# A change to a kernel

A Trainium2 kernel in Tile for eight cores. Each change is traced through the code before it is run; then its result is given, and at the end why.

## The inputs

From the reference program:

~~~python
D_MODEL = 1024
BATCH = 1
SEQ = 256
DEPTH = 2
GRID_W = 64
CTX_LEN = 256
RET_HEADS = 4
RET_DK = 128
RET_DV = 256
RET_CHUNK = 128
RET_GAMMA_EXP0 = 5
NA_HEADS = 8
NA_DH = 64
NA_KH_MAX = 8
NA_KW = 16
FOU_GROUPS = 4
FOU_DG = 128
N_BRANCH = 3
D_FF = 2816
ROPE_BASE = 10000.0
LN_EPS = 1e-6
RET_QK_W = RET_HEADS * RET_DK
RET_V_W = RET_HEADS * RET_DV
NA_W = NA_HEADS * NA_DH
FOU_W = FOU_GROUPS * FOU_DG
SPLIT_SIZES = (RET_QK_W, RET_QK_W, RET_V_W, RET_V_W, NA_W, NA_W, NA_W, FOU_W, N_BRANCH * D_MODEL)
SPLIT_POINTS = tuple(sum(SPLIT_SIZES[:i + 1]) for i in range(len(SPLIT_SIZES) - 1))
D_IN = sum(SPLIT_SIZES)
DEEPNORM_ALPHA = (2 * DEPTH) ** 0.25
DEEPNORM_BETA = (8 * DEPTH) ** -0.25
kernel_name = 'hybrid_retention_natten_fnet_prefix_trunk'
~~~

The reference program's inputs, by name, type and shape, before any split over the cores:

~~~text
x: bfloat16 [1, 256, 1024]
c: bfloat16 [1, 1024]
ctx: bfloat16 [1, 256, 1024]
c_ctx: bfloat16 [1024]
ada_w: bfloat16 [2, 1024, 9216]
ada_b: bfloat16 [2, 9216]
ln_w: bfloat16 [2, 3, 1024]
ln_b: bfloat16 [2, 3, 1024]
ffa_w1: bfloat16 [2, 1024, 2816]
ffa_w3: bfloat16 [2, 1024, 2816]
ffa_w2: bfloat16 [2, 2816, 1024]
mix_w_in: bfloat16 [2, 1024, 8192]
ret_decay_logit: bfloat16 [2, 2, 4]
ret_gn_w: bfloat16 [2, 1024]
ret_gn_b: bfloat16 [2, 1024]
ret_w_out: bfloat16 [2, 1024, 1024]
na_rpb: bfloat16 [2, 8, 15, 31]
na_w_out: bfloat16 [2, 512, 1024]
fou_w_out: bfloat16 [2, 512, 1024]
mix_w_o: bfloat16 [2, 1024, 1024]
ffb_w1: bfloat16 [2, 1024, 2816]
ffb_w3: bfloat16 [2, 1024, 2816]
ffb_w2: bfloat16 [2, 2816, 1024]
~~~

## The kernel

This version passes the check below. Parts that the changes do not touch are left out, as marked.

~~~python
import numpy as np
import ml_dtypes
from concourse import mybir
import concourse.bass as bass
bf = mybir.dt.bfloat16
f32 = mybir.dt.float32
i32 = mybir.dt.int32
ALU = mybir.AluOpType
ACTF = mybir.ActivationFunctionType
G = [list(range(8))]
C8 = ("core_a", "core_b", "hbm")
ALPHA = float(4 ** 0.25)
# ... lines 13 to 34 left out
def _tables():
# ... lines 36 to 38 left out
    rot = np.zeros((128, 128))
# ... lines 40 to 58 left out
    for qt in range(2):
        for pp in range(128):
# ... lines 61 to 71 left out
def kernel(tc, ins, outs):
    nc = tc.nc
    V, S, PE, GP, SY = nc.vector, nc.scalar, nc.tensor, nc.gpsimd, nc.sync
    T = {k: nc.inline_tensor(v, name="tb_" + k) for k, v in _tables().items()}
    pid = SY.partition_id()
    from contextlib import ExitStack
    es = ExitStack()
    with es:
        cst = es.enter_context(tc.sbuf_pool(name="cst", bufs=1))
        wp = es.enter_context(tc.sbuf_pool(name="wp", bufs=2))
        ap = es.enter_context(tc.sbuf_pool(name="ap", bufs=2))
        sp = es.enter_context(tc.sbuf_pool(name="sp", bufs=2))
        pm = es.enter_context(tc.psum_pool(name="pm", bufs=3))
# ... lines 85 to 90 stand in the diff
            return f"{s}{cnt[0]}"
        def ptile(shape, dt=f32):
            return pm.tile(shape, dt, tag="mm", name=nm("mm"))
        def stile(shape, dt, tag, bufs=None):
            if bufs:
                return sp.tile(shape, dt, tag=tag, name=nm(tag), bufs=bufs)
            return sp.tile(shape, dt, tag=tag, name=nm(tag))
        cv = cst.tile([128, 2], bf, name="cv")
        S.dma_start(out=cv[:, 0:1], in_=ins["c"].rearrange("a p -> p a"))
        S.dma_start(out=cv[:, 1:2], in_=ins["c_ctx"].rearrange("(p a) -> p a", a=1))
        tb = cst.tile([128, NTB], bf, name="tb")
        ident = tb[:, 0:128]
        S.dma_start(out=ident, in_=T["all"][:, 0:128])
        pkb = cst.tile([72, 2, 128], bf, name="pkb")
        S.dma_start(out=pkb[:], in_=ins["ada_b"].rearrange("l (m p) -> m l p", p=128))
# ... lines 106 to 118 left out
        def load_ada(l, q):
            t = wp.tile([128, 3072], bf, tag="ada", name=nm("ada"), bufs=2)
            for e in range(2):
                bulk(t[:, e * 1536 : e * 1536 + 1536], ins["ada_w"][l, :, 3072 * q + e * 1536 : 3072 * q + e * 1536 + 1536])
            ada[l, q] = t
        def load_ffn(w1, w3, w2, l):
            a = wp.tile([128, 8, 352], bf, tag="w1", name=nm("w1"), bufs=2)
            for e in range(2):
                bulk(a[:, 4 * e : 4 * e + 4], ins[w1][l, 512 * e : 512 * e + 512].rearrange("(k p) c -> p k c", p=128))
            b = wp.tile([128, 8, 352], bf, tag="w3", name=nm("w3"), bufs=2)
            for e in range(2):
                bulk(b[:, 4 * e : 4 * e + 4], ins[w3][l, 512 * e : 512 * e + 512].rearrange("(k p) c -> p k c", p=128))
            c = wp.tile([128, 3, 1024], bf, tag="w2", name=nm("w2"), bufs=2)
            for e in range(2):
                bulk(c[:, e, :], ins[w2][l, 128 * e : 128 * e + 128])
            bulk(c[0:96, 2, :], ins[w2][l, 256:352])
            return a, b, c
        NW = 1344
        O_RQ, O_RK, O_RG, O_G, O_NQ, O_V = 0, 128, 256, 384, 768, 896
        def load_mix(l):
            t = wp.tile([128, 8, NW], bf, tag="win", name=nm("win"), bufs=1)
            src = ins["mix_w_in"][l]
# ... lines 141 to 154 left out
            wr = wp.tile([128, 8, 128], bf, tag="wr", name=nm("wr"))
            bulk(wr[:], ins["ret_w_out"][l].rearrange("(k p) c -> p k c", p=128))
            wn = wp.tile([128, 8, 128], bf, tag="wn", name=nm("wn"))
            bulk(wn[0:64], ins["na_w_out"][l].rearrange("(k p) c -> p k c", p=64))
            bulk(wn[64:128], ins["fou_w_out"][l].rearrange("(k p) c -> p k c", p=64))
            wo = wp.tile([128, 1024], bf, tag="wo", name=nm("wo"))
# ... lines 161 to 164 left out
        for st, nme in ((0, "x"), (1, "ctx")):
# ... lines 166 to 168 left out
        Wa0 = load_ffn("ffa_w1", "ffa_w3", "ffa_w2", 0)
        bulk(xrow[1][:], ins["ctx"][0].rearrange("(a p) d -> p a d", p=128))
        xo = cst.tile([64, 1024], bf, name="xo")
        for st, nme in ((0, "x"), (1, "ctx")):
# ... lines 173 to 175 left out
        S.dma_start(out=pk[0:48, :], in_=ins["ln_w"].rearrange("l j (t p) -> (l j t) p", p=128))
        S.dma_start(out=pk[48:96, :], in_=ins["ln_b"].rearrange("l j (t p) -> (l j t) p", p=128))
        S.dma_start(out=pk[96:98, :], in_=ins["ret_gn_w"][:, :])
        S.dma_start(out=pk[98:100, :], in_=ins["ret_gn_b"][:, :])
        lg = cst.tile([1, 4], bf, name="lg")
        S.dma_start(out=lg[:], in_=ins["ret_decay_logit"].rearrange("l d h -> h (l d)"))
        bulk(tb[:, 128:NTB], T["all"][:, 128:NTB])
        dftd = cst.tile([128, 128], bf, name="dftd")
        SY.dma_start(out=dftd[:], in_=T["dftd"][:, bass.ds(pid % 2, 1), :].rearrange("p a b -> p (a b)"))
        rot = tb[:, 128:256]
        cs = tb[:, 256:768].rearrange("p (a b) -> p a b", a=2)
        dftn = tb[:, 768:1792].rearrange("p (a b) -> p a b", a=2)
# ... lines 188 to 193 left out
        idf = cst.tile([128, 128], f32, name="idf")
# ... lines 195 to 203 left out
        S.activation(cf[:], cv[:], ACTF.Tanh, scale=0.5)
        cf2 = cst.tile([128, 2], f32, name="cf2")
        V.scalar_tensor_tensor(cf2[:], cf[:], 1.0, cv[:], ALU.add, ALU.mult)
        cb = cst.tile([128, 4], bf, name="cb")
        V.tensor_scalar(cb[:, 0:2], cf2[:], 0.5, None, ALU.mult)
        V.scalar_tensor_tensor(cb[:, 2:4], cf2[:], 0.5, cb[:, 0:2], ALU.mult, ALU.subtract)
        pkT = cst.tile([128, 104], f32, name="pkT")
        abT = cst.tile([128, 2, 72], f32, name="abT")
        def load_ab():
            pt2 = pl.tile([128, 2, 72], bf, tag="pl", name=nm("pl"))
            for l in range(2):
                PE.transpose(pt2[:, l, :], pkb[:, l, :], ident[0:72, 0:72])
            V.tensor_copy(abT[:], pt2[:])
        def load_params():
            pt = pl.tile([128, 104], bf, tag="pl", name=nm("pl"))
            PE.transpose(pt[:, 0:100], pk[0:100, :], ident[0:100, 0:100])
            V.tensor_copy(pkT[:, 0:100], pt[:, 0:100])
        def lnw(l, j):
            return pkT[:, (l * 3 + j) * 8 : (l * 3 + j) * 8 + 8]
# ... lines 223 to 233 stand in the diff
            V.tensor_tensor(mp[:].rearrange("p (b v) -> p b v", v=2), pc[:], ps[:, :, 2:4], ALU.add)
            rc = stile([128, 8, n], f32, "mr", 1)
            with tc.collective(replica_groups=G, shared_outs=[rc[:]], sems=1, stream="m") as cc:
# ... lines 237 to 242 stand in the diff
            V.tensor_tensor(mv, mv, abT[:, l, j0 * 8 : j1 * 8].unsqueeze(2).to_broadcast([128, n // 2, 2]), ALU.add)
            for j in range(j0, j1):
                q = mods[l][:, j]
                if j % 3 == 1:
# ... lines 247 to 252 stand in the diff
            return v.unsqueeze(1).to_broadcast([128, 8, w])
        IS_D = 1.0 / 1024.0
        LNC = {}
        def prep_ln():
            w, b = pkT[:, 0:48], pkT[:, 48:96]
            C = cst.tile([128, 48, 8], bf, name="lnc")
# ... lines 259 to 261 left out
            V.scalar_tensor_tensor(C[:, :, 2], w, 2 * IS_D, w, ALU.mult, ALU.mult)
            V.scalar_tensor_tensor(C[:, :, 3], w, 2 * IS_D, b, ALU.mult, ALU.mult)
            V.scalar_tensor_tensor(C[:, :, 5], w, IS_D, w, ALU.mult, ALU.mult)
            V.tensor_scalar(C[:, :, 6], b, IS_D, None, ALU.mult)
            V.scalar_tensor_tensor(C[:, :, 7], b, IS_D, b, ALU.mult, ALU.mult)
            ps = pl.tile([128, 384], f32, tag="pl", name=nm("pl"))
            PE.matmul(ps[0:32, :], onesb[:], C[:].rearrange("p a c -> p (a c)"), start=True, stop=True)
            Q = cst.tile([32, 6, 8], f32, name="lnq")
            V.tensor_reduce(Q[:], ps[0:32, :].rearrange("p (a t c) -> p a c t", a=6, t=8), mybir.AxisListType.X, ALU.add)
            K = cst.tile([32, 6, 6], f32, name="lnk")
            V.tensor_copy(K[:, :, 0], Q[:, :, 1])
# ... lines 273 to 276 left out
            sq = stile([32, 6], f32, "lsq", 1)
            V.tensor_tensor(sq[:], Q[:, :, 6], Q[:, :, 6], ALU.mult)
# ... lines 279 to 292 stand in the diff
                sc, sh = mods[nxt[0]][:, 3 * nxt[1] + 1], mods[nxt[0]][:, 3 * nxt[1]]
                GP.tensor_tensor(c[:, :, :, 0], sc, bw, ALU.mult)
                GP.tensor_tensor(c[:, :, :, 1], sc, bb, ALU.mult)
                GP.tensor_copy(c[:, :, :, 2], sc)
# ... lines 297 to 309 stand in the diff
            S.activation(zz[:, :, 1, :], z, ACTF.Square)
            return zz
        CF = []
        for st in range(2):
            t = cst.tile([32, 4, 6], f32, name=f"cf{st}")
            V.memset(t[:], 0.0)
# ... lines 316 to 321 stand in the diff
                (r,) = cc.sems
                inc = cc.remote_dma_broadcast_einops(h[:], mine[:], remote_sem=r, repeat="R p k n -> S p k R n")
                cc.wait_inc(r, inc, acquire=[h[:]])
            return h
        def first_norm(st):
# ... lines 327 to 343 left out
            for q in range(2):
                pt = ptile([128, 4, 256], bf)
# ... lines 346 to 350 left out
        def first_h(st, pts):
            h = ap.tile([128, 8, 8, 32], bf, tag=f"h{st}", name=nm("h"), bufs=1)
            for t in range(8):
                o = h[:, t].rearrange("p r n -> p (r n)")
                i = pts[t // 4][:, t % 4, :]
                a, b = mods[0][:, 1, t, st : st + 1], mods[0][:, 0, t, st : st + 1]
                if t % 2:
                    S.activation(o, i, ACTF.Identity, scale=a, bias=b)
                else:
                    V.tensor_scalar(o, i, a, b, ALU.mult, ALU.add)
            return h
        def resid0(st, s):
            u = stile([128, 256], f32, f"u{st}", 1)
            V.tensor_scalar(u[:].rearrange("p (a b) -> p a b", a=8), s, ALPHA, None, ALU.mult)
            ps = pz.tile([128, 256], f32, tag=f"z{st}", name=nm("pz"))
            PE.matmul(ps[:], idf[:], u[:], start=True, stop=False)
# ... lines 367 to 383 stand in the diff
            zz = rowsum(z)
# ... lines 385 to 392 stand in the diff
                PE.matmul(pt[0:32, 0:4], zz[:, t, 0, :], C[:, t, 0:4], start=(t == 0), stop=(t == 7))
# ... lines 394 to 399 stand in the diff
            V.scalar_tensor_tensor(v[:], sm[:, 0:1], sm[:, 0:1], sm[:, 4:5], ALU.mult, ALU.subtract, reverse1=True)
            GP.tensor_tensor(cf[:, 2, 4:5], v[:], mhalf[0:32, 0:1], ALU.pow)
            r0 = cf[:, 2, 4:5]
            if nxt is not None:
                uaq = stile([32, 3], f32, "uaq")
                V.scalar_tensor_tensor(uaq[:], K[:, 0:3], sm[:, 0:1], sm[:, 1:4], ALU.mult, ALU.add)
                pp = stile([32, 4], f32, "ppq")
# ... lines 407 to 411 left out
                V.tensor_scalar(v2[:, 0:1], pp[:, 3:4], r0, K[:, 5:6], ALU.mult, ALU.add)
                GP.tensor_tensor(cf[:, 1, 1:2], v2[:, 0:1], mhalf[0:32, 0:1], ALU.pow)
                V.scalar_tensor_tensor(v2[:, 1:2], uaq[:, 0:1], r0, K[:, 3:4], ALU.mult, ALU.add)
            V.tensor_tensor(cf[:, 3, 4:5], r0, sm[:, 0:1], ALU.mult)
            h = None
            if nxt is not None:
# ... lines 418 to 424 stand in the diff
                a = stile([128, 8, 32], f32, "ma", 1)
                V.tensor_tensor(a[:], z, P[:, :, 0:32], ALU.mult)
# ... lines 427 to 439 stand in the diff
            P = ptile([128, 8, 32])
            for t in range(8):
# ... lines 442 to 451 stand in the diff
            src = ap.tile([128, 8, 8, 32], bf, tag=f"src{st}", name=nm("src"), bufs=1)
            for t2 in range(4):
                ps = py.tile([128, 2, 256], f32, tag="py", name=nm("py"))
                for q in range(2):
                    t = t2 * 2 + q
                    for k in range(nk):
                        PE.matmul(ps[:, q, :], lhs(k, t), rhs(k), start=(k == 0), stop=(k == nk - 1))
                for q in range(2):
                    t = t2 * 2 + q
                    o = src[:, :, t, :]
                    i = ps[:, q, :].rearrange("p (s n) -> p s n", s=8)
                    g = gate[:, t : t + 1]
                    if t % 4 != 3:
# ... lines 465 to 470 stand in the diff
            gt = stile([128, 3, 256], bf, f"g{st}", 1)
            for m in range(3):
                mw = 128 if m < 2 else 96
                ps = ptile([128, 2, 256])
                for wi, w in ((0, w1), (1, w3)):
                    for k in range(8):
                        PE.matmul(ps[0:mw, wi, :], w[:, k, m * 128 : m * 128 + mw], h[:, k].rearrange("p r n -> p (r n)"), start=(k == 0), stop=(k == 7))
                th = stile([128, 256], f32, "th", 2)
                S.activation(th[0:mw], ps[0:mw, 0, :], ACTF.Tanh, scale=0.5)
# ... lines 480 to 494 stand in the diff
        def prep_masks():
            ps = pl.tile([128, 4], f32, tag="pl", name=nm("pl"))
            PE.matmul(ps[:], one1[:], lg[:], start=True, stop=True)
            lgv = cst.tile([128, 4], f32, name="lgv")
            V.tensor_copy(lgv[:], ps[:])
            ab = cst.tile([128, 4], f32, name="lab")
            S.activation(ab[:], lgv[:], ACTF.Abs)
            ex = cst.tile([128, 4], f32, name="lex")
            S.activation(ex[:], ab[:], ACTF.Exp, scale=-1.0)
            ln = cst.tile([128, 4], f32, name="lln")
# ... lines 505 to 529 left out
        def prep_bias():
            rt = cst.tile([14, 128], bf, name="rpbt")
            V.memset(rt[:], 0.0)
            for l in range(2):
                S.dma_start(out=rt[7 * l : 7 * l + 7, 48:79], in_=ins["na_rpb"][l, 0, 4:11, :])
            scr0 = nc.dram_tensor("rpb_scr0", [14, 128], bf)
            scr = nc.dram_tensor("rpb_scr", [14, 64, 128], bf)
            SY.dma_start(out=scr0[:, :], in_=rt[:])
            SY.dma_start(out=scr[:, :, :], in_=scr0[:, :].unsqueeze(1).to_broadcast([14, 64, 128]))
            base = scr[:, :, :]
            for l in range(2):
                bt = wp.tile([128, 2, 256], bf, tag="braw", name=nm("braw"))
                for r in range(4):
                    off = (7 * l + 3 - r) * 64 * 128 + 63
                    src = bass.AP(base.tensor, off, [[127, 64], [64 * 128, 4], [1, 64]])
                    SY.dma_start(
                        out=bt[64 * (r % 2) : 64 * (r % 2) + 64, r // 2, :].rearrange("p (i c) -> p i c", i=4),
                        in_=src,
                    )
# ... lines 549 to 555 stand in the diff
                for k in range(8):
                    PE.matmul(ps, lv(o, k), h[:, k].rearrange("p r n -> p (r n)"), start=(k == 0), stop=(k == 7))
            key = f"{st}"
            kr = ap.tile([128, 2, 256], f32, tag="qk" + key, name=nm("qk"), bufs=1)
            ps = ptile([128, 2, 256])
            if full:
                mm(O_RQ, ps[:, 0, :])
            mm(O_RK, ps[:, 1, :])
            if full:
# ... lines 565 to 578 stand in the diff
                ps = ptile([128, 448])
                for k in range(8):
                    PE.matmul(ps[:, 0:vw], h[:, k, 4 * nt : 4 * nt + 4].rearrange("p r n -> p (r n)"), win[:, k, O_V : O_V + vw], start=(k == 0), stop=(k == 7))
                if nt == 0:
# ... lines 583 to 588 stand in the diff
            mm(O_NQ, ps[:])
            V.tensor_copy(nqk[:, 1, :], ps[64:128, :])
# ... lines 591 to 597 stand in the diff
                S.activation(th[:], ps[:], ACTF.Tanh, scale=0.5)
# ... lines 599 to 613 stand in the diff
                ps = ptile([128, 2, 256])
                for mt in range(2):
                    PE.matmul(ps[:, mt, :], Q["qk"][:, 1, mt * 128 : mt * 128 + 128], R["qk"][:, 0, :], start=True, stop=True)
# ... lines 617 to 622 stand in the diff
                i = 0
                for at, v in ats:
                    for mt in range(2):
                        PE.matmul(po[:, nt, :], at[:, mt, nt * 128 : nt * 128 + 128], v[:, mt, 0:256], start=(i == 0), stop=(i == nmm - 1))
# ... lines 627 to 631 left out
            for nt in range(2):
                V.bn_aggr(mv[:, nt, :], bs[:, nt, :])
            ve = stile([128, 2], f32, "ve")
            V.tensor_scalar(ve[:], mv[:, :, 1], EPS, None, ALU.add)
            gr = stile([128, 2], f32, "gr")
            GP.tensor_tensor(gr[:], ve[:], mhalf[:], ALU.pow)
# ... lines 638 to 781 stand in the diff
        fr = stile([32, 1024], bf, "pT", 1)
        V.tensor_copy(fr[:], pt[:].rearrange("p a b -> p (a b)"))
        fo = wp.tile([32, 8, 1024], bf, tag="win", name="fo", bufs=1)
        with tc.collective(replica_groups=G, shared_outs=[fo[:]], sems=1, stream="h0") as cc:
            (r,) = cc.sems
            inc = cc.remote_dma_broadcast_einops(fo[:], fr[:], remote_sem=r, repeat="R p f -> S p R f")
            cc.wait_inc(r, inc, acquire=[fo[:]])
        SY.dma_start(out=outs[0][0].rearrange("(r p) d -> p r d", p=32), in_=fo[:])
~~~

## The check

Each version is built for the chip and then run in the instruction-level simulator with its race detector on. The run must end, and the outputs must be finite and agree with the reference within bounds. A version can fail by a data race, a semaphore race, a deadlock, NaN or inf, wrong values, a read of memory that it has not written, or a refusal by the build. The simulator fills memory that was never written with NaN and refuses most reads of bytes that still belong to an earlier tile. Tile gives a tile its slot at its first write; tiles of one tag take their slots in the order in which the code first writes them, while other ready work may be reordered; a deadlock over slots is found when the kernel is built. The race detector takes semaphore waits and drains, with what follows from them, as order. Queue order serves between TensorE's matmuls and transposes, except in the row-tile case below; on another engine it does not order a compute instruction's write after an earlier compute instruction's read, whatever the distance. It also counts as data races, when nothing orders them, two engines on one PSUM bank and 32-partition quadrant, reads included; two matmuls from different row tiles of one tiling mode into one bank and quadrant; and two Pool instructions in which different Q7 cores both read or both write the same 16 partitions, the cores being counted from each operand's start partition. A wait on an engine's compute instruction covers its earlier compute instructions. Most reads of SBUF or PSUM bytes last written under another tensor's name are refused, padding included.

## Change 1, to the kernel above

~~~diff
--- before.py
+++ after.py
@@ -85,6 +85,34 @@
         py = es.enter_context(tc.psum_pool(name="py", bufs=2))
         pz = es.enter_context(tc.psum_pool(name="pz", bufs=1))
         pl = es.enter_context(tc.psum_pool(name="pl", bufs=1))
+        class Driver:
+            def __init__(self):
+                self.gens, self.now, self.done = [], 0, set()
+            def add(self, prio, gen):
+                self.gens.append([prio, 0 if not self.gens else self.now, None, gen])
+                self.gens.sort(key=lambda g: g[0])
+            def run(self):
+                while self.gens:
+                    for g in self.gens:
+                        if g[2] is not None and g[2] in self.done:
+                            g[1], g[2] = max(g[1], self.now), None
+                    free = [g for g in self.gens if g[2] is None]
+                    ready = [g for g in free if g[1] <= self.now]
+                    if not ready:
+                        self.now = min(g[1] for g in free)
+                        continue
+                    g = ready[0]
+                    try:
+                        r = next(g[3])
+                    except StopIteration:
+                        self.gens.remove(g)
+                        continue
+                    if isinstance(r, str):
+                        g[2] = r
+                    else:
+                        self.now += r[0]
+                        g[1] = self.now + r[1]
+        D = Driver()
         cnt = [0]
         def nm(s):
             cnt[0] += 1
@@ -223,11 +251,12 @@
         def lnb(l, j):
             return pkT[:, 48 + (l * 3 + j) * 8 : 48 + (l * 3 + j) * 8 + 8]
         mods = [cst.tile([128, 9, 8, 2], f32, name=f"mods{l}") for l in range(2)]
-        def ada_part(l, j0, j1):
+        def ada_part(l, j0, j1, mul=None):
             n = (j1 - j0) * 16
             ps = pl.tile([128, 24, 4], f32, tag="pl", name=nm("pl"))
             for b in range(j0 * 8, j1 * 8):
                 PE.matmul(ps[:, b - j0 * 8, :], ada[l, j0 // 3][:, (b - j0 * 8) * 128 : (b - j0 * 8) * 128 + 128], cb[:], start=True, stop=True)
+            yield 700, 300
             mp = stile([128, n], f32, "mp", 1)
             pc = stile([128, n // 2, 2], f32, "mc", 1)
             V.tensor_copy(pc[:], ps[:, :, 0:2])
@@ -237,6 +266,7 @@
                 (r,) = cc.sems
                 inc = cc.remote_dma_broadcast_einops(rc[:], mp[:], remote_sem=r, repeat="R p f -> S p R f")
                 cc.wait_inc(r, inc, acquire=[rc[:]])
+            yield 0, 4000
             mv = mods[l][:, j0:j1].rearrange("p j t v -> p (j t) v")
             mv1 = mods[l][:, j0:j1].rearrange("p j t v -> p (j t v)")
             V.tensor_reduce(mv1, rc[:].rearrange("p r f -> p f r"), mybir.AxisListType.X, ALU.add)
@@ -247,6 +277,7 @@
                     V.tensor_scalar(q, q, 1.0, None, ALU.add)
                 elif j % 3 == 2:
                     V.tensor_scalar(q, q, 0.5 if j == 5 else 0.25, None, ALU.mult)
+            D.done.add(f"mods{l}{j0 // 3}")
         def bc(v, w=32):
             return v.unsqueeze(2).to_broadcast([128, 8, w])
         def bcr(v, w=32):
@@ -279,14 +310,16 @@
             V.scalar_tensor_tensor(K[:, :, 5], Q[:, :, 7], EPS, sq[:], ALU.add, ALU.subtract)
             for i in range(6):
                 LNC[i // 3, i % 3] = (C[:, 8 * i : 8 * i + 8], K[:, i])
-        cvT = cst.tile([128, 8, 64], f32, name="cvT")
-        V.memset(cvT[:], 0.0)
+        cvT = cst.tile([128, 8, 2, 6], f32, name="cvT")
+        cvB = cst.tile([128, 8, 2, 32], bf, name="cvB")
+        V.memset(cvB[:], 0.0)
         CVS = {}
         def prep_cv(l, jn, nxt):
-            c = cvT[:].rearrange("p t (s q) -> p t s q", s=2)
+            c = cvT[:]
             bw = lnw(l, jn).unsqueeze(2).to_broadcast([128, 8, 2])
             bb = lnb(l, jn).unsqueeze(2).to_broadcast([128, 8, 2])
             if nxt is None:
+                GP.memset(c[:, :, :, 0:4], 0.0)
                 GP.tensor_copy(c[:, :, :, 4], bw)
                 GP.tensor_copy(c[:, :, :, 5], bb)
             else:
@@ -297,13 +330,18 @@
                 GP.tensor_copy(c[:, :, :, 3], sh)
                 GP.tensor_scalar(c[:, :, :, 4], bw, ALPHA, None, ALU.mult)
                 GP.tensor_scalar(c[:, :, :, 5], bb, ALPHA, None, ALU.mult)
-            CV = wp.tile([64, 1024], f32, tag="cv", name=nm("cv"), bufs=2)
-            for e in range(2):
-                pt = pl.tile([64, 512], f32, tag="pl", name=nm("pl"))
-                for t in range(4):
-                    PE.transpose(pt[:, t * 128 : t * 128 + 128], cvT[:, 4 * e + t, :], idf[:])
-                S.activation(CV[:, e * 512 : e * 512 + 512], pt[:], ACTF.Copy)
+            V.tensor_copy(cvB[:, :, :, 0:6], c)
+            V.tensor_tensor(cvB[:, :, :, 6:12], c, cvB[:, :, :, 0:6], ALU.subtract)
+            V.tensor_copy(cvB[:, :, :, 12:18], cvB[:, :, :, 0:6])
+            yield 0, 2000
+            CV = wp.tile([64, 1024], bf, tag="cv", name=nm("cv"), bufs=2)
+            pt = pl.tile([64, 1024], bf, tag="pl", name=nm("pl"))
+            for t in range(8):
+                PE.transpose(pt[:, t * 128 : t * 128 + 128], cvB[:, t].rearrange("p a b -> p (a b)"), ident)
+            S.activation(CV[:], pt[:], ACTF.Copy)
             CVS[l, jn] = CV
+            D.done.add(f"cv{l}{jn}")
+            yield 500, 0
         def rowsum(z):
             zz = stile([128, 8, 2, 32], bf, "zz")
             V.tensor_copy(zz[:, :, 0, :], z)
@@ -316,6 +354,7 @@
             V.memset(t[:, 1, 3:4], 1.0)
             V.memset(t[:, 3, 5:6], 1.0)
             CF.append(t)
+        CB = [cst.tile([32, 4, 18], bf, name=f"cb{st}") for st in range(2)]
         def gather_h(st, mine):
             h = ap.tile([128, 8, 8, 32], bf, tag=f"h{st}", name=nm("h"), bufs=1)
             with tc.collective(replica_groups=G, shared_outs=[h[:]], sems=1, stream=f"h{st}") as cc:
@@ -367,17 +406,21 @@
             return ps
         def rows_of(st, g, pt):
             o = 32 * st
+            c, b = CF[st][:, g : g + 2], CB[st]
+            V.tensor_copy(b[:, g : g + 2, 0:12].rearrange("p g (a c) -> p g a c", a=2), c.unsqueeze(2).to_broadcast([32, 2, 2, 6]))
+            V.tensor_tensor(b[:, g : g + 2, 12:18], c, b[:, g : g + 2, 0:6], ALU.subtract)
             for e in range(2):
-                PE.matmul(pt[o : o + 6, e * 32 : e * 32 + 32], CF[st][:, g + e, :], idf[0:32, 0:32], start=True, stop=True)
-            rc = stile([64, 64], f32, f"rc{st}{g}", 1)
-            V.tensor_copy(rc[o : o + 6, :], pt[o : o + 6, 0:64])
-            return rc[o : o + 6, :]
+                PE.matmul(pt[o : o + 18, e * 32 : e * 32 + 32], b[:, g + e, :], ident[0:32, 0:32], start=True, stop=True)
+            rc = stile([64, 64], bf, f"rc{st}{g}", 1)
+            V.tensor_copy(rc[o : o + 18, :], pt[o : o + 18, 0:64])
+            return rc[o : o + 18, :]
         def boundary(st, src, ps, l, jn, nxt):
             rv = ap.tile([128, 8, 8, 32], bf, tag=f"rv{st}", name=nm("rv"), bufs=1)
             with tc.collective(replica_groups=G, shared_outs=[rv[:]], sems=1, stream=f"r{st}") as cc:
                 (r,) = cc.sems
                 inc = cc.remote_dma_broadcast_einops(rv[:], src[:], remote_sem=r, rearrange="R p S k n -> S p R k n")
                 cc.wait_inc(r, inc, acquire=[rv[:]])
+            yield 0, 2600
             for q in range(8):
                 PE.matmul(ps[:], ident, rv[:, q].rearrange("p a b -> p (a b)"), start=False, stop=(q == 7))
             z = ps[:].rearrange("p (a b) -> p a b", a=8)
@@ -385,8 +428,10 @@
             zs = stile([128, 8, 32], f32, "z")
             S.activation(zs[:], z, ACTF.Copy)
             z = zs[:]
+            yield 900, 900
+            yield f"cv{l}{jn}"
             C, K = LNC[l, jn]
-            CV = CVS[l, jn][32 * st : 32 * st + 6]
+            CV = CVS[l, jn][32 * st : 32 * st + 18]
             cf = CF[st]
             pt = pl.tile([128, 256], f32, tag="pl", name=nm("pl"))
             for t in range(8):
@@ -394,6 +439,7 @@
             PE.matmul(pt[0:32, 4:6], onef[:], epsf[:], start=True, stop=False)
             for t in range(8):
                 PE.matmul(pt[0:32, 4:6], zz[:, t, 1, :], C[:, t, 4:6], start=False, stop=(t == 7))
+            yield 450, 0
             sm = stile([32, 6], f32, "st")
             V.tensor_copy(sm[:], pt[0:32, 0:6])
             v = stile([32, 1], f32, "vr")
@@ -418,7 +464,9 @@
                 r2 = cf[:, 1, 1:2]
                 V.tensor_scalar(cf[:, 0:2, 0], cf[:, 2:4, 4], r2, None, ALU.mult)
                 V.tensor_scalar(cf[:, 1, 2:3], v2[:, 1:2], r2, -1.0, ALU.mult, ALU.mult)
-                rc = rows_of(st, 0, pt[:, 64:128])
+                yield 0, 4000
+                rc = rows_of(st, 0, pl.tile([128, 64], f32, tag="pl", name=nm("pl")))
+                yield 60, 350
                 P = ptile([128, 8, 64])
                 for t in range(8):
                     PE.matmul(P[:, t, :], CV[:, t * 128 : t * 128 + 128], rc, start=True, stop=True)
@@ -427,13 +475,18 @@
                 mine = ap.tile([128, 8, 32], bf, tag=f"mine{st}", name=nm("mine"))
                 V.tensor_tensor(mine[:], a[:], P[:, :, 32:64], ALU.add)
                 h = gather_h(st, mine)
-            rc = rows_of(st, 2, pt[:, 128:192])
+                t_h = D.now + 4400
+            else:
+                yield 0, 1000
+            rc = rows_of(st, 2, pl.tile([128, 64], f32, tag="pl", name=nm("pl")))
+            yield 500, 350
             if nxt is None:
                 P = ptile([128, 8, 64])
                 for t in range(8):
                     PE.matmul(P[:, t, :], CV[:, t * 128 : t * 128 + 128], rc, start=True, stop=True)
                 a = stile([128, 8, 32], f32, "ma", 1)
                 V.tensor_tensor(a[:], z, P[:, :, 0:32], ALU.mult)
+                yield 400, 1000
                 fb = stile([128, 8, 32], bf, "fb", 1)
                 V.tensor_tensor(fb[:], a[:], P[:, :, 32:64], ALU.add)
                 return fb, None
@@ -442,10 +495,12 @@
                 PE.matmul(P[:, t, :], CV[:, t * 128 : t * 128 + 128], rc[:, 0:32], start=True, stop=True)
             u = stile([128, 256], f32, f"u{st}", 1)
             V.tensor_tensor(u[:].rearrange("p (a b) -> p a b", a=8), z, P[:], ALU.mult)
+            yield 400, 1200
             ps = pz.tile([128, 256], f32, tag=f"z{st}", name=nm("pz"))
             PE.matmul(ps[:], idf[:], u[:], start=True, stop=False)
             for t in range(8):
                 PE.matmul(ps[:, t * 32 : t * 32 + 32], CV[:, t * 128 : t * 128 + 128], rc[:, 32:64], start=False, stop=False)
+            yield 700, max(0, t_h - D.now - 700)
             return ps, h
         evc = [0]
         def proj_out(st, lhs, rhs, nk, gate):
@@ -465,6 +520,8 @@
                         S.activation(o, i, ACTF.Copy, scale=g)
                     else:
                         V.tensor_scalar(o, i, g, None, ALU.mult)
+                yield 2 * nk * 107, 0
+            yield 0, 800
             return src
         def ffn(st, h, W, gate):
             w1, w3, w2 = W
@@ -480,15 +537,16 @@
                 u = stile([128, 256], f32, "u")
                 V.scalar_tensor_tensor(u[0:mw], th[0:mw], 1.0, ps[0:mw, 0, :], ALU.add, ALU.mult)
                 V.tensor_tensor(gt[0:mw, m, :], u[0:mw], ps[0:mw, 1, :], ALU.mult)
+                yield 16 * 107, (1100 if m == 2 else 0)
             def kw(k):
                 return 128 if k < 2 else 96
-            return proj_out(
+            return (yield from proj_out(
                 st,
                 lambda k, t: w2[0 : kw(k), k, t * 128 : t * 128 + 128],
                 lambda k: gt[0 : kw(k), k, :],
                 3,
                 gate,
-            )
+            ))
         DMX = [None, None]
         DMC = [None, None]
         BIAS = [None, None]
@@ -549,7 +607,7 @@
                 b = cst.tile([128, 2, 256], bf, name=f"bias{l}")
                 V.tensor_tensor(b[:], bt[:], msk[:], ALU.add)
                 BIAS[l] = b
-        def mixer_proj(st, h, win, full):
+        def mixer_proj(st, l, h, win, full):
             R = {}
             lv = lambda o, k: win[:, k, o : o + 128]
             def mm(o, ps):
@@ -565,14 +623,8 @@
                 S.activation(kr[:], ps[:], ACTF.Copy)
             else:
                 S.activation(kr[:, 1], ps[:, 1], ACTF.Copy)
-            if st == 0:
-                p2 = ptile([128, 512])
-                PE.matmul(p2[:], rotf[:], kr[:].rearrange("p a b -> p (a b)"), start=True, stop=True)
-                a = stile([128, 2, 256], f32, "ob", 1)
-                V.tensor_tensor(a[:], p2[:].rearrange("p (a b) -> p a b", a=2), cs[:, 1, :].unsqueeze(1).to_broadcast([128, 2, 256]), ALU.mult)
-                V.tensor_tensor(kr[:], kr[:], cs[:, 0, :].unsqueeze(1).to_broadcast([128, 2, 256]), ALU.mult)
-                V.tensor_tensor(kr[:], kr[:], a[:], ALU.add)
             R["qk"] = kr
+            yield (1700 if full else 860), 0
             vw = 448 if full else 320
             vt = ap.tile([128, 2, 448], bf, tag="v" + key, name=nm("v"), bufs=1)
             for nt in range(2):
@@ -583,6 +635,15 @@
                     S.activation(vt[:, nt, 0:vw], ps[:, 0:vw], ACTF.Copy)
                 else:
                     V.tensor_copy(vt[:, nt, 0:vw], ps[:, 0:vw])
+                yield (1500 if full else 1100), 0
+                if st == 0 and nt == 0:
+                    p2 = ptile([128, 512])
+                    PE.matmul(p2[:], rotf[:], kr[:].rearrange("p a b -> p (a b)"), start=True, stop=True)
+                    a = stile([128, 2, 256], f32, "ob", 1)
+                    V.tensor_tensor(a[:], p2[:].rearrange("p (a b) -> p a b", a=2), cs[:, 1, :].unsqueeze(1).to_broadcast([128, 2, 256]), ALU.mult)
+                    V.tensor_tensor(kr[:], kr[:], cs[:, 0, :].unsqueeze(1).to_broadcast([128, 2, 256]), ALU.mult)
+                    V.tensor_tensor(kr[:], kr[:], a[:], ALU.add)
+                    yield 860, 0
             R["v"] = vt
             nqk = ap.tile([64, 2, 256], bf, tag="nqk" + key, name=nm("nqk"), bufs=1)
             ps = ptile([128, 256])
@@ -591,7 +652,8 @@
             if full:
                 V.tensor_scalar(nqk[:, 0, :], ps[0:64, :], 0.125, None, ALU.mult)
             R["nqk"] = nqk
-            if full:
+            yield 860, 0
+            def gates():
                 ps = ptile([128, 256])
                 mm(O_RG, ps[:])
                 th = stile([128, 256], f32, "th", 2)
@@ -599,15 +661,30 @@
                 sg = ap.tile([128, 256], f32, tag="sg" + key, name=nm("sg"), bufs=1)
                 V.scalar_tensor_tensor(sg[:], th[:], 1.0, ps[:], ALU.add, ALU.mult)
                 R["sg"] = sg
+                D.done.add(f"sg{l}{st}")
+                yield 860, 0
                 tg = ap.tile([128, 3, 256], bf, tag="tg" + key, name=nm("tg"), bufs=1)
                 for b in range(3):
                     ps = ptile([128, 256])
                     mm(O_G + 128 * b, ps[:])
                     S.activation(tg[:, b, :], ps[:], ACTF.Tanh, scale=0.5)
+                    yield 860, 0
                 R["tg"] = tg
+                D.done.add(f"tg{l}{st}")
+            if full:
+                D.add(1 + 2 * st, gates())
+            D.done.add(f"R{l}{st}")
             return R
+        def gather_o(st, om, w):
+            ro = ap.tile([128, 8, 256], bf, tag=f"ro{w}", name=nm("ro"), bufs=1)
+            with tc.collective(replica_groups=G, shared_outs=[ro[:]], sems=1, stream=f"o{w}") as cc:
+                (r,) = cc.sems
+                inc = cc.remote_dma_broadcast_einops(ro[:], om[:], remote_sem=r, repeat="R p n -> S p R n")
+                cc.wait_inc(r, inc, acquire=[ro[:]])
+            return ro
         def mixer_core(st, l, R, RC):
-            om = ap.tile([128, 2, 256], bf, tag=f"om{st}", name=nm("om"), bufs=1)
+            omr = ap.tile([128, 256], bf, tag=f"omr{st}", name=nm("omr"), bufs=1)
+            omn = ap.tile([128, 256], bf, tag=f"omn{st}", name=nm("omn"), bufs=1)
             srcs = [(R, DMX[l])] + ([(RC, DMC[l])] if RC is not None else [])
             ats = []
             for Q, dm in srcs:
@@ -617,6 +694,28 @@
                 at = stile([128, 2, 256], bf, "at", 4)
                 V.tensor_tensor(at[:], ps[:], dm[:], ALU.mult)
                 ats.append((at, Q["v"]))
+                yield 860, 0
+            nk = 512 if RC is not None else 256
+            pT = stile([128, 4, 256], bf, "pT", 1)
+            pns = []
+            for qt in range(2):
+                ps = ptile([128, 512])
+                q = R["nqk"][:, 0, qt * 128 : qt * 128 + 128]
+                PE.matmul(ps[:, 0:256], q, R["nqk"][:, 1, :], start=True, stop=(RC is None))
+                if RC is not None:
+                    PE.matmul(ps[:, 0:256], ident, BIAS[l][:, qt, :], start=False, stop=True)
+                    PE.matmul(ps[:, 256:512], q, RC["nqk"][:, 1, :], start=True, stop=True)
+                mx = stile([128, 1], f32, "mx")
+                V.tensor_reduce(mx[:], ps[:, 0:nk], mybir.AxisListType.X, ALU.max, negate=True)
+                pe_ = stile([128, 512], bf, "pe")
+                sm = stile([128, 1], f32, "sm")
+                S.activation(pe_[:, 0:nk], ps[:, 0:nk], ACTF.Exp, bias=mx[:], accum_out=sm[:])
+                rs = stile([128, 1], f32, "rs")
+                V.reciprocal(rs[:], sm[:])
+                pn = stile([128, 512], bf, "pn")
+                V.tensor_scalar(pn[:, 0:nk], pe_[:, 0:nk], rs[:], None, ALU.mult)
+                pns.append(pn)
+                yield 400, 0
             po = ptile([128, 2, 256])
             nmm = 2 * len(ats)
             for nt in range(2):
@@ -638,144 +737,153 @@
             on = stile([128, 2, 128], bf, "on", 1)
             for nt in range(2):
                 V.tensor_scalar(on[:, nt, :], po[:, nt, 0:128], mv[:, nt, 0:1], gr[:, nt : nt + 1], ALU.subtract, ALU.mult)
+            yield 214 * len(ats) * 2, 0
+            pu = ptile([128, 512])
+            for nt in range(2):
+                PE.matmul(pu[:], R["v"][:, nt, 320:448], dftn[:, nt, :], start=(nt == 0), stop=(nt == 1))
+            us = stile([128, 2, 256], bf, "us", 1)
+            S.activation(us[:].rearrange("p a b -> p (a b)"), pu[:], ACTF.Copy)
+            yield 430, 800
+            for qt in range(2):
+                pp = ptile([128, 4, 128], bf)
+                for kt in range(nk // 128):
+                    PE.transpose(pp[:, kt, :], pns[qt][:, kt * 128 : kt * 128 + 128], ident)
+                S.activation(pT[:, 0 : nk // 128, qt * 128 : qt * 128 + 128], pp[:, 0 : nk // 128, :], ACTF.Copy)
+                yield 220, 0
+            yield 0, 800
+            pnf = ptile([128, 2, 256])
+            vs = [(R["v"], 0), (R["v"], 1)] + ([(RC["v"], 0), (RC["v"], 1)] if RC is not None else [])
+            for i, (v, mt) in enumerate(vs):
+                PE.matmul(pnf[0:64, 0, :], v[:, mt, 256:320], pT[:, i, :], start=(i == 0), stop=(i == len(vs) - 1))
+            V.tensor_copy(omn[0:64], pnf[0:64, 0, :])
+            pf = ptile([128, 256])
+            for e in range(2):
+                PE.matmul(pf[64:128, :], dftd[:, e * 64 : e * 64 + 64], us[:, e, :], start=(e == 0), stop=(e == 1))
+            V.tensor_copy(omn[64:128], pf[64:128, :])
+            ron = gather_o(st, omn, "n")
+            yield 700, 0
             pt = ptile([128, 256], bf)
             for nt in range(2):
                 PE.transpose(pt[:, nt * 128 : nt * 128 + 128], on[:, nt, :], ident)
             f = stile([128, 256], f32, "gf", 1)
             S.activation(f[:], pt[:], ACTF.Identity, scale=pkT[:, 96 + l : 97 + l], bias=pkT[:, 98 + l : 99 + l])
-            V.scalar_tensor_tensor(om[:, 0, :], f[:], 0.5, R["sg"][:], ALU.mult, ALU.mult)
-            nk = 512 if RC is not None else 256
-            pT = stile([128, 4, 256], bf, "pT", 1)
-            for qt in range(2):
-                ps = ptile([128, 512])
-                q = R["nqk"][:, 0, qt * 128 : qt * 128 + 128]
-                PE.matmul(ps[:, 0:256], q, R["nqk"][:, 1, :], start=True, stop=(RC is None))
-                if RC is not None:
-                    PE.matmul(ps[:, 0:256], ident, BIAS[l][:, qt, :], start=False, stop=True)
-                    PE.matmul(ps[:, 256:512], q, RC["nqk"][:, 1, :], start=True, stop=True)
-                mx = stile([128, 1], f32, "mx")
-                V.tensor_reduce(mx[:], ps[:, 0:nk], mybir.AxisListType.X, ALU.max, negate=True)
-                pe_ = stile([128, 512], bf, "pe")
-                sm = stile([128, 1], f32, "sm")
-                S.activation(pe_[:, 0:nk], ps[:, 0:nk], ACTF.Exp, bias=mx[:], accum_out=sm[:])
-                rs = stile([128, 1], f32, "rs")
-                V.reciprocal(rs[:], sm[:])
-                pn = stile([128, 512], bf, "pn")
-                V.tensor_scalar(pn[:, 0:nk], pe_[:, 0:nk], rs[:], None, ALU.mult)
-                pp = ptile([128, 4, 128], bf)
-                for kt in range(nk // 128):
-                    PE.transpose(pp[:, kt, :], pn[:, kt * 128 : kt * 128 + 128], ident)
-                S.activation(pT[:, 0 : nk // 128, qt * 128 : qt * 128 + 128], pp[:, 0 : nk // 128, :], ACTF.Copy)
-            pnf = ptile([128, 2, 256])
-            vs = [(R["v"], 0), (R["v"], 1)] + ([(RC["v"], 0), (RC["v"], 1)] if RC is not None else [])
-            for i, (v, mt) in enumerate(vs):
-                PE.matmul(pnf[0:64, 0, :], v[:, mt, 256:320], pT[:, i, :], start=(i == 0), stop=(i == len(vs) - 1))
-            V.tensor_copy(om[0:64, 1, :], pnf[0:64, 0, :])
-            pu = ptile([128, 512])
-            for nt in range(2):
-                PE.matmul(pu[:], R["v"][:, nt, 320:448], dftn[:, nt, :], start=(nt == 0), stop=(nt == 1))
-            us = stile([128, 2, 256], bf, "us", 1)
-            S.activation(us[:].rearrange("p a b -> p (a b)"), pu[:], ACTF.Copy)
-            pf = ptile([128, 256])
-            for e in range(2):
-                PE.matmul(pf[64:128, :], dftd[:, e * 64 : e * 64 + 64], us[:, e, :], start=(e == 0), stop=(e == 1))
-            V.tensor_copy(om[64:128, 1, :], pf[64:128, :])
-            return om
-        def mixer_out(st, l, om, R, W, gate):
+            yield f"sg{l}{st}"
+            V.scalar_tensor_tensor(omr[:], f[:], 0.5, R["sg"][:], ALU.mult, ALU.mult)
+            ror = gather_o(st, omr, "r")
+            yield 120, 4500
+            return ror, ron
+        def mixer_out(st, l, ro, R, W, gate):
             win, wr, wn, wo = W
-            ro = ap.tile([128, 8, 2, 256], bf, tag=f"ro", name=nm("ro"), bufs=1)
-            with tc.collective(replica_groups=G, shared_outs=[ro[:]], sems=1, stream=f"o{st}") as cc:
-                (r,) = cc.sems
-                inc = cc.remote_dma_broadcast_einops(ro[:], om[:], remote_sem=r, repeat="R p a n -> S p R a n")
-                cc.wait_inc(r, inc, acquire=[ro[:]])
+            ror, ron = ro
+            yield f"tg{l}{st}"
             tg = R["tg"]
-            us = []
-            for b in range(3):
+            us = {}
+            for b in (1, 2, 0):
                 ps = ptile([128, 256])
                 for q in range(8):
                     if b == 0:
-                        PE.matmul(ps[:], wr[:, q, :], ro[:, q, 0, :], start=(q == 0), stop=(q == 7))
+                        PE.matmul(ps[:], wr[:, q, :], ror[:, q, :], start=(q == 0), stop=(q == 7))
                     elif b == 1:
-                        PE.matmul(ps[:], wn[0:64, q, :], ro[0:64, q, 1, :], start=(q == 0), stop=(q == 7))
+                        PE.matmul(ps[:], wn[0:64, q, :], ron[0:64, q, :], start=(q == 0), stop=(q == 7))
                     else:
-                        PE.matmul(ps[:], wn[64:128, q, :], ro[64:128, q, 1, :], start=(q == 0), stop=(q == 7))
+                        PE.matmul(ps[:], wn[64:128, q, :], ron[64:128, q, :], start=(q == 0), stop=(q == 7))
                 u = stile([128, 256], f32, ("gmu", "gm2", "gva")[b], 1)
                 V.scalar_tensor_tensor(u[:], tg[:, b, :], 1.0, ps[:], ALU.add, ALU.mult)
-                us.append(u)
+                us[b] = u
+                yield 900, 0
             w = stile([128, 256], f32, "gd", 1)
-            V.tensor_tensor(w[:], us[0][:], us[1][:], ALU.add)
+            V.tensor_tensor(w[:], us[1][:], us[2][:], ALU.add)
             y = stile([128, 256], bf, "yy", 1)
-            V.tensor_tensor(y[:], w[:], us[2][:], ALU.add)
-            return proj_out(st, lambda k, t: wo[:, t * 128 : t * 128 + 128], lambda k: y[:], 1, gate)
-        load_ab()
-        ada_part(0, 0, 3)
+            V.tensor_tensor(y[:], w[:], us[0][:], ALU.add)
+            yield 0, 900
+            return (yield from proj_out(st, lambda k, t: wo[:, t * 128 : t * 128 + 128], lambda k: y[:], 1, gate))
         X, CX = 0, 1
-        pts = [first_norm(st) for st in range(1)]
-        h = [first_h(X, pts[0]), None]
         rotf = cst.tile([128, 128], f32, name="rotf")
-        V.tensor_copy(rotf[:], rot)
-        pxt = pl.tile([128, 8, 64], bf, tag="pl", name="pxt")
-        for t in range(8):
-            PE.transpose(pxt[:, t, :], xo[:, t * 128 : t * 128 + 128], ident[0:64, 0:64])
-        ps = [resid0(st, pxt[:, :, st * 32 : st * 32 + 32]) for st in range(2)]
+        ps = [None, None]
+        Wa = [Wa0, None]
+        Wb = [None, None]
+        Wm = [None, None]
+        RR = {}
+        res = {}
         def gate(l, j, st):
             return mods[l][:, 3 * j + 2, :, st]
-        Wm = [None, None]
-        Wm[0] = load_mix(0)
-        src0 = ffn(X, h[X], Wa0, gate(0, 0, X))
-        h[CX] = first_h(CX, first_norm(CX))
-        load_params()
-        prep_ln()
-        ada_part(0, 3, 6)
-        prep_cv(0, 0, (0, 1))
-        ps[X], h[X] = boundary(X, src0, ps[X], 0, 0, (0, 1))
-        src1 = ffn(CX, h[CX], Wa0, gate(0, 0, CX))
-        load_ada(0, 2)
-        prep_masks()
-        prep_bias()
-        ps[CX], h[CX] = boundary(CX, src1, ps[CX], 0, 0, (0, 1))
-        ada_part(0, 6, 9)
-        prep_cv(0, 1, (0, 2))
-        for l in range(2):
-            if l == 1:
-                for st in (X, CX):
-                    src = ffn(st, h[st], Wa1, gate(l, 0, st))
-                    ps[st], h[st] = boundary(st, src, ps[st], l, 0, (l, 1))
-            if l == 0:
-                Wb = load_ffn("ffb_w1", "ffb_w3", "ffb_w2", 0)
-                load_ada(1, 0)
-                load_ada(1, 1)
-                Wa1 = load_ffn("ffa_w1", "ffa_w3", "ffa_w2", 1)
-                Wm[1] = load_mix(1)
-                Wb1 = load_ffn("ffb_w1", "ffb_w3", "ffb_w2", 1)
-            else:
-                Wb = Wb1
-            W = Wm[l]
-            RX = mixer_proj(X, h[X], W[0], True)
-            RC = mixer_proj(CX, h[CX], W[0], l == 0)
-            omx = mixer_core(X, l, RX, RC)
-            sts = (X, CX) if l == 0 else (X,)
-            src = mixer_out(X, l, omx, RX, W, gate(l, 1, X))
-            if l == 0:
-                omc = mixer_core(CX, l, RC, None)
-            ps[X], h[X] = boundary(X, src, ps[X], l, 1, (l, 2))
-            if l == 0:
-                src = mixer_out(CX, l, omc, RC, W, gate(l, 1, CX))
-                ps[CX], h[CX] = boundary(CX, src, ps[CX], l, 1, (l, 2))
-                ada_part(1, 0, 3)
-                prep_cv(0, 2, (1, 0))
-                load_ada(1, 2)
-                ada_part(1, 3, 6)
-                prep_cv(1, 0, (1, 1))
-            else:
-                prep_cv(1, 2, None)
-            for st in sts:
-                src = ffn(st, h[st], Wb, gate(l, 2, st))
-                ps[st], h[st] = boundary(st, src, ps[st], l, 2, (1, 0) if l == 0 else None)
-            if l == 0:
-                ada_part(1, 6, 9)
-                prep_cv(1, 1, (1, 2))
-        fb = ps[X]
+        def start_residual():
+            pxt = pl.tile([128, 8, 64], bf, tag="pl", name="pxt")
+            for t in range(8):
+                PE.transpose(pxt[:, t, :], xo[:, t * 128 : t * 128 + 128], ident[0:64, 0:64])
+            for st in range(2):
+                ps[st] = resid0(st, pxt[:, :, st * 32 : st * 32 + 32])
+        def stream(st):
+            if st == CX:
+                yield 0, 9000
+            pts = first_norm(st)
+            yield 1800, 0
+            yield "mods00"
+            h = first_h(st, pts)
+            yield 0, 1500
+            for l in range(2):
+                src = yield from ffn(st, h, Wa[l], gate(l, 0, st))
+                pz_, h = yield from boundary(st, src, ps[st], l, 0, (l, 1))
+                yield f"mixw{l}"
+                R = RR[l, st] = yield from mixer_proj(st, l, h, Wm[l][0], l == 0 or st == X)
+                if st == CX and l == 1:
+                    return
+                yield f"masks"
+                if st == X:
+                    yield f"R{l}{CX}"
+                    while (l, CX) not in RR:
+                        yield 0, 100
+                ro = yield from mixer_core(st, l, R, RR[l, CX] if st == X else None)
+                src = yield from mixer_out(st, l, ro, R, Wm[l], gate(l, 1, st))
+                ps[st], h = yield from boundary(st, src, pz_, l, 1, (l, 2))
+                src = yield from ffn(st, h, Wb[l], gate(l, 2, st))
+                ps[st], h = yield from boundary(st, src, ps[st], l, 2, (1, 0) if l == 0 else None)
+            res["out"] = ps[st]
+        def aux():
+            load_ab()
+            yield from ada_part(0, 0, 3)
+            start_residual()
+            Wm[0] = load_mix(0)
+            load_ada(0, 2)
+            load_params()
+            prep_ln()
+            yield 500, 0
+            yield from ada_part(0, 3, 6)
+            yield from prep_cv(0, 0, (0, 1))
+            V.tensor_copy(rotf[:], rot)
+            Wb[0] = load_ffn("ffb_w1", "ffb_w3", "ffb_w2", 0)
+            load_ada(1, 0)
+            Wa[1] = load_ffn("ffa_w1", "ffa_w3", "ffa_w2", 1)
+            load_ada(1, 1)
+            D.done.add("mixw0")
+            yield 0, 6000
+            prep_masks()
+            prep_bias()
+            D.done.add("masks")
+            yield 0, 4000
+            yield from ada_part(0, 6, 9)
+            yield from prep_cv(0, 1, (0, 2))
+            load_ada(1, 2)
+            yield 0, 20000
+            yield from ada_part(1, 0, 3)
+            yield from prep_cv(0, 2, (1, 0))
+            yield 0, 10000
+            Wm[1] = load_mix(1)
+            D.done.add("mixw1")
+            Wb[1] = load_ffn("ffb_w1", "ffb_w3", "ffb_w2", 1)
+            yield from ada_part(1, 3, 6)
+            yield from prep_cv(1, 0, (1, 1))
+            yield 0, 10000
+            yield from ada_part(1, 6, 9)
+            yield from prep_cv(1, 1, (1, 2))
+            yield from prep_cv(1, 2, None)
+        D.add(0, stream(X))
+        D.add(2, stream(CX))
+        D.add(-1, aux())
+        ET = mybir.EngineType
+        with tc.manual_schedule(engines={ET.PE, ET.Pool}):
+            D.run()
+        fb = res["out"]
         pt = pl.tile([32, 8, 128], bf, tag="pl", name="pt")
         for t in range(8):
             PE.transpose(pt[:, t, :], fb[:, t, :], ident)
~~~

### Trace

1. Hunks in order.
 - `Driver` interleaves generators by priority over a simulated clock.
 - `ada_part` gains two yields and a `mods` key.
 - `prep_cv` uses `cvT` [128,8,2,6], a bf16 hi/lo `cvB`, one `pl` tile [64,1024] bf16, and `CV` in bf16 (tag "cv", `bufs=2`).
 - `rows_of` builds 18 bf16 rows from `CB`.
 - `boundary` yields often and takes fresh `pl` tiles (`bufs=1`).
 - `proj_out`, `ffn` and `mixer_proj` yield; `gates` becomes its own generator.
 - `mixer_core` splits `om` into `omr`/`omn`, gathered into tags "ror"/"ron" (`bufs=1`, shared by both streams).
 - The main loop becomes `stream(X)`, `stream(CX)` and `aux`, under `tc.manual_schedule(engines={ET.PE, ET.Pool})`.

2. Is the hi/lo arithmetic right? `b` holds hi, hi, lo of the coefficients and `cvB` holds hi, lo, hi of the vectors. The 18-row product is hi·hi + hi·lo + lo·hi, leaving an error near 2^-16. `V.memset(cvB[:], 0.0)` covers columns 18 to 31. All six `cvT` columns are written in both branches, with `GP.memset(c[:, :, :, 0:4], 0.0)` serving the last one. The [64,1024] bf16 tile is 2048 bytes a partition, exactly one bank. `CV[32 * st : 32 * st + 18]` and `rc[o : o + 18, :]` start on the same partition. This closes.

3. Can `Driver` run with every generator blocked? The keys `mods00`, `cv..`, `mixw.` and `masks` come from `aux`, which never yields a string. `sg`/`tg` come from `gates`, and `R{l}{st}` from `mixer_proj`. `RR` is set before CX next yields. No Python failure appears.

4. What does the interleaving do to slots? Ordinary dependencies point backward in traced order. A slot wait can point forward: when all slots of its tag are held, a tile's first write waits for every accessor of one of the holders, even accessors traced later. With PE in traced order, such a wait is fatal if it holds something PE needs before that accessor. Risky tags include "pl" (1), "mm" (3), "cv" (2), "ron"/"ror" (1), "pT"/"on"/"us" (1). The traced order is fixed by the printed yields, so the clock can be run by hand.

5. First trips. `aux` issues `ada_part(0,0,3)` (now 700). X runs `first_norm` (2500) and blocks on `mods00`. CX sleeps to 11500. `aux` finishes mods at 6500, then `start_residual` and `prep_ln` (7000). X `first_h` is at 7700, before CX's `first_norm` at 14336, so X's two "mm" tiles have traced readers by then. `prep_cv(0,0)` puts its transposes at 16136, before X's boundary asks for `cv00`. `aux` then sleeps to 22636, does masks and bias, and sleeps to 28128.

6. Middle trips. `ada_part(0,6,9)` is at 28482; `prep_cv(0,1)` GP ops are at 33824 and transposes near 35824. The "cv" tag then holds (0,0) and (0,1), with no wait. `aux` sleeps 20000, to 56324. X finishes boundary (0,0) at about 36324, runs `mixer_proj` to 42744 and waits for `R01`. X's gates run to 46184. CX boundary (0,0) resumes, passes `yield 0, 4000`, and ends at 55444. CX `mixer_proj` shares PE with `ada_part(1,0,3)` and ends at 61704.

7. X `mixer_core` starts at 61704. `aux` at 63424 issues `prep_cv(0,2)` GP ops, with transposes at 65510. Its `CV` is the third "cv" tile, so it needs (0,0) released; CX's last use of (0,0) was traced before 55444. This closes. `aux` then sleeps 10000, to 76010.

8. Do X and CX collide on "on", "us", "pT"? In X's first 800 gap (65510) CX only issues its `at` matmuls. In the second gap (67310) it issues its two softmax steps, after X's `pns` transposes. X then issues `pnf`, `pf` and the `on` transposes by 68930, before CX's `po`. No collision. CX's gather into "ron" (71948) precedes X's `mixer_out` reads (73628 to 75428). That is a forward wait, but those X matmuls need only gathers traced earlier, so it resolves.

9. Last stretch. At 76328 `aux` issues `load_mix(1)` and `ada_part(1,3,6)`; the queue of `bulk` is in a left-out line. The load's forward wait on CX's remaining gate matmul concerns a DMA, not PE, if `bulk` is not on Pool. The collective is at 77888, with `yield 0, 4000` to 81888. CX `mixer_out` occupies 77888 to 81444 and X `proj_out` fits inside. X's boundary (0,1) issues its `rv` gather near 80544 and sleeps 2600. At 81888 `aux` issues `prep_cv(1,0)` GP ops and yields to 83888.

10. Where are the (0,1) readers when `prep_cv(1,0)` resumes? X resumes near 83200, issues only the eight `ident` matmuls, and does `yield 900, 900` (now 84100, ready 85000). CX has just finished `proj_out` at 83200 and its `rv` gather is still ahead. At 84100 `aux` goes first (priority -1). It traces `pt = pl.tile([64, 1024], bf, ...)`, eight transposes, then `S.activation(CV[:], pt[:], ACTF.Copy)`.

11. That `CV` is the fourth "cv" tile, (1,0). With `bufs=2` its slot needs (0,1) or an earlier tile freed; (0,0) already went to (0,2). (0,2) is read only by the later boundary (l=0, jn=2). (0,1) is read by `PE.matmul(P[:, t, :], CV[...], rc, ...)` in both streams' boundary (0,1), all traced after 84100. So the activation cannot start, and `pt` keeps the only "pl" slot.

12. Can those matmuls get ahead? X next writes `pt = pl.tile([128, 256], ...)` with the stats matmuls, which need that "pl" slot. First writes of one tag go in code order and PE is in traced order, so X's P matmuls stay behind. The cycle is: `CV(1,0)` waits for the X and CX readers of `CV(0,1)`; those wait for a "pl" tile; "pl" waits for the activation writing `CV(1,0)`.

13. Could small timing errors undo it? CX still owes 800 + 2600 + 900 + 900 + 450 + 4000 and more before its last (0,1) read, over 10000 units after 84100. `aux` has no `yield` that waits for a stream, so a few hundred units either way do not help. The old sequence called `prep_cv(1, 0, (1, 1))` only after both boundary (0,1) calls.

14. Weighing. The numerics and operands close, and the "ron"/"ror" reuse resolves. The slot cycle between "cv" and "pl" follows from the printed yields and pool sizes on every schedule. The forecast is that the builder reports a slot deadlock before anything is simulated.

Verdict before the run: it deadlocks (chance of passing: 9 in 100).

### Result

The version deadlocked.

~~~text
concourse.bass_interp.DeadlockException: Deadlock detected!
Tile w1258_1528 (needed by I-1529, InstDMACopy from kernel.py::137) is waiting for a slot of tag 'w1' of pool 'wp' (bufs=2); all of that tag's slots are held by w158_513, w162_526.
Tile w3259_1531 (needed by I-1532, InstDMACopy from kernel.py::137) is waiting for a slot of tag 'w3' of pool 'wp' (bufs=2); all of that tag's slots are held by w359_516, w363_529.
Tile pl291_1707 (needed by I-1708, InstMatmult from kernel.py::438) is waiting for a slot of tag 'pl' of pool 'pl' (bufs=1); all of that tag's slots are held by pl290_1697.
Tile cv289_1696 (needed by I-1706, InstActivation from kernel.py::341) is waiting for a slot of tag 'cv' of pool 'wp' (bufs=2); all of that tag's slots are held by cv125_933, cv199_1305.
If the tiles on a line above must be live at the same time, raise bufs= for their tag or give some of them another tag.
Core 0, ins I-1533, InstDMACopy from kernel.py::137 deadlocked waiting for instruction I-1529, InstDMACopy from kernel.py::137 to complete in instruction I-1533
Core 0, ins I-1535, InstDMACopy from kernel.py::137 deadlocked waiting for instruction I-1530, InstDMACopy from kernel.py::137 to complete in instruction I-1535
Core 0, ins I-1709, InstMatmult from kernel.py::438 deadlocked waiting for instruction I-1708, InstMatmult from kernel.py::438 to start in instruction I-1709
Core 0, ins I-1710, InstMatmult from kernel.py::438 deadlocked waiting for instruction I-1709, InstMatmult from kernel.py::438 to start in instruction I-1710
Core 0, ins I-1714, InstMatmult from kernel.py::438 deadlocked waiting for instruction I-1713, InstMatmult from /opt
~~~

## Trying a fix

Steps 11 and 12 hold: cv289_1696 is CV(1,0), cv125_933 and cv199_1305 are CV(0,1) and CV(0,2), and pl290_1697 blocks pl291_1707. The w1 and w3 waits are for Wb[0] readers behind that PE stall. With more slots for tag "cv", CV(1,0) need not wait for untraced readers.

~~~diff
--- before.py
+++ after.py
@@ -335,5 +335,5 @@
             V.tensor_copy(cvB[:, :, :, 12:18], cvB[:, :, :, 0:6])
             yield 0, 2000
-            CV = wp.tile([64, 1024], bf, tag="cv", name=nm("cv"), bufs=2)
+            CV = wp.tile([64, 1024], bf, tag="cv", name=nm("cv"), bufs=4)
             pt = pl.tile([64, 1024], bf, tag="pl", name=nm("pl"))
             for t in range(8):
~~~

With four slots CV(1,0) starts at once, and CV(1,1) takes the slot of the finished CV(0,0). Four bf16 tiles take 8 KiB a partition, as the two f32 tiles did. The risk is a hidden race or another forward slot wait in layer 1, where the held Wb[1] loads wait only for traced-earlier ffn readers. Chance of passing: 66 in 100.

The patched version passed the check.

The run passed, so four "cv" slots cure the fault for the check; the patched version was not run on a chip. All of the change stays; only SBUF is given up. The run printed no clock value or slot choice: the slot of CV(0,0) stays an estimate. "wait only for traced-earlier ffn readers" is false: `Wb[1]` is loaded before `Wb[0]`'s readers are traced. A second `pl` slot was not to be had for nothing: the tags of `pm`, `py`, `pz` and `pl` already take the eight PSUM banks.

## Why change 1 failed

The stated Tile rules decide it: tiles of one tag are first written in code order, and a slot stays taken until the last accessor of its tile is done. `manual_schedule` adds that PE keeps code order, so a PSUM tile whose copy waits for a later PE reader closes a cycle when the next tile of its tag, with no other slot of that tag to come free, is written on PE before that reader. Before the change `prep_cv(1, 0, (1, 1))` was called after both streams' `boundary(..., l, 1, (l, 2))` of layer 0, so the readers of `CV(0,1)` were already placed.

On a chip. The build stops while the instructions are being ordered, so no program exists and nothing reaches a chip.

The trace in hindsight. Steps 10 to 12 decided it, and they hold. The clock values in steps 5 to 10 are estimates of the driver's schedule that no run prints. Step 9 left the queue of `bulk` open; the message shows the DMA waits on w1 and w3, which the trace did not list. That they never ended follows from the stall: the patched version leaves those tags as they were, and it passed. The forward wait on "ron" in step 8 does not appear in the message, and the patched version keeps that tag too.

To carry over. When a change interleaves generators and fixes one engine's order, check, for each tag whose slots can all be taken, whether a holder's reader can wait on a slot whose last readers come later on that engine, behind the next tile of the tag.
